# A change to a kernel

A Trainium2 kernel in raw Bass. Each change is traced through the code before it is run; then its result is given, and at the end why.

## The inputs

From the reference program:

~~~python
D_MODEL = 1024
BATCH = 1
SEQ = 512
DEPTH = 2
N_A_LAYERS = DEPTH // 2
N_B_LAYERS = DEPTH - N_A_LAYERS
D_FF = ((8 * D_MODEL // 3 + 255) // 256) * 256
N_FFN_PER_LAYER = 2
POOL_WINDOWS = (2, 4, 8, 16)
POOL_GROUPS = len(POOL_WINDOWS)
POOL_GROUP_DIM = D_MODEL // POOL_GROUPS
ATTN_GROUPS = ((128, 1), (512, 4), (2048, 16))
N_ATTN_GROUPS = len(ATTN_GROUPS)
HEAD_DIM = 64
HEADS_PER_GROUP = D_MODEL // (2 * HEAD_DIM)
QKV_WIDTH = N_ATTN_GROUPS * HEADS_PER_GROUP * HEAD_DIM
O_WIDTH = HEADS_PER_GROUP * HEAD_DIM
ROPE_THETA = 10000.0
N_NORMS_PER_LAYER = 6
RMS_EPS = 1e-6
NEG_BIG = -1e30
CTX_LEN = 256
GRID_W = 64
N_MIXERS = 4
GROUP_W = D_MODEL // N_MIXERS
D_MIX = GROUP_W * N_MIXERS
HG_DK = 64
HG_DV = 64
HG_HEADS = GROUP_W // HG_DV
HG_CHUNK = 64
GA_HEADS = GROUP_W // HEAD_DIM
GA_KV = GA_HEADS // 2
DF_V = 64
DF_QK = DF_V // 2
DF_HEADS = GROUP_W // DF_V
WN_HEADS = GROUP_W // HEAD_DIM
WN_KV = WN_HEADS // 2
WINDOW = 128
Q_BLOCK = 128
LN_EPS = 1e-5
def setup_inputs(seed=0):
    out = dict(first_inputs(seed))
    for name, value in second_inputs(seed + 1).items():
        if name != "x":
            out[name + "_2"] = value
    return out
def setup_inputs(seed=0):
    import zlib
    import numpy as np
    out = dict(_drawn_inputs(seed))
    spreads = {}
    factors = {'ctx_2': 8.0,
     'c_ctx_2': 4.564,
     'b_ada_2': 7.286,
     'hg_lb_logits_2': 8.0,
     'hg_norm_g_2': 8.0,
     'ga_q_norm_g_2': 8.0,
     'ga_k_norm_g_2': 8.0,
     'df_lambda_2': 8.0,
     'df_subln_g_2': 8.0,
     'wn_sink_2': 8.0}
    for name, (base, spread) in spreads.items():
        noise = np.random.default_rng([zlib.crc32(name.encode()), seed]).standard_normal(out[name].shape)
        drawn = base * np.exp(spread * noise) if base else spread * noise
        out[name] = __import__('jax').numpy.asarray(drawn.astype(out[name].dtype))
    for name, factor in factors.items():
        out[name] = (out[name] * factor).astype(out[name].dtype)
    return out
~~~

## The kernel

This version passes the check below. Parts that the changes do not touch are left out, as marked.

~~~python
import math
from contextlib import ExitStack, nullcontext
import numpy as np
import concourse.bass as bass
from concourse import mybir
from concourse.alu_op_type import AluOpType as ALU
F32 = mybir.dt.float32
F32R = mybir.dt.float32r
BF16 = mybir.dt.bfloat16
I32 = mybir.dt.int32
ACT = mybir.ActivationFunctionType
AX = mybir.AxisListType
# ... lines 13 to 15 left out
SEQ, CTX = 512, 256
# ... lines 17 to 20 left out
DEPTH = 2
EPS, LN_EPS = 1e-6, 1e-5
NEG = -1e30
HEAD = 64
A_WIN = (128, 128, 128)
A_DIL = (1, 4, 16)
A_HEADS = 8
GRID_W = 64
# ... lines 29 to 37 stand in the diff
NQ = TOK // P
LQ = SEQ // P
TILE = KC * P
RAW, SPLIT = 4, 2
PIECE = 2 * P
FOUR = 4 * P
GROUPS = DEPTH * 3 * D // FOUR
ADA_STAGES = (("pool",), ("ffn", 0, 1), ("ffn", 1, 0), ("dilated",), ("ffn", 1, 1))
# ... lines 46 to 59 left out
CON_WIDTHS = {"ident": P, "blk": P, "rot32": P, "invf": 1, "cnt": 4 * PAD, "sel": 4,
# ... lines 61 to 73 left out
def constants():
# ... lines 75 to 80 left out
        first = (d // 32) % 2 == 0
# ... lines 82 to 85 left out
    c["cnt"] = np.stack([np.broadcast_to(1.0 / np.minimum(np.arange(PAD) + 1, w), (P, PAD)) for w in POOL_WINDOWS], 1).reshape(P, -1)
# ... lines 87 to 94 left out
        first = ((p // h) % 2 == 0)[:, None]
# ... lines 96 to 148 left out
        for number, part in enumerate(FF_PARTS):
# ... lines 150 to 161 left out
        for what, m in POOL_TILES:
# ... lines 163 to 167 left out
        for hp, g, what in DILATED_TILES:
# ... lines 169 to 174 left out
        for what, a in MIXER_TILES:
# ... lines 176 to 200 left out
LOADED = [n for n, ada in enumerate(IS_ADA) if not ada]
# ... lines 202 to 215 left out
    before = [n for n in range(m) if (n in AHEAD) == (m in AHEAD) and (n in AHEAD or slot_of(n) == slot_of(m))]
# ... lines 217 to 224 left out
        e, step = b + 1, None
# ... lines 226 to 274 left out
        hp, g, what = fill
# ... lines 276 to 283 left out
        for _, (hp, g, what) in ends:
# ... lines 285 to 542 left out
        for step in some:
# ... lines 544 to 591 left out
        return first not in ("products", "step") or ("finish", ("i", SCANS[w // 2 % 2])) in steps
# ... lines 593 to 626 left out
    for number in range(2):
# ... lines 628 to 640 left out
        wait = 2 if a == 3 else 0
# ... lines 642 to 703 left out
    def take(self, name, k=1):
        at = self.n.get(name, 0)
        self.n[name] = at + k
        return at
# ... lines 708 to 714 left out
def build(nc, wts, par, con, tab, masks, levels, pos, x, ctx_in, out, spill, stop=None):
    ctx = ExitStack()
    with ctx:
        def sb(name, shape, dt=F32):
            return ctx.enter_context(nc.sbuf_tensor(name, shape, dt))
        def sem(name):
            return ctx.enter_context(nc.semaphore(name))
        raw = sb("raw", [P, RAW, TILE])
        wh = sb("wh", [P, SPLIT, TILE], F32R)
        wl = sb("wl", [P, SPLIT, TILE], F32R)
        xh = sb("xh", [P, KC, TOK], F32R)
        xl = sb("xl", [P, KC, TOK], F32R)
        ah = sb("ah", [P, KC * TOK], F32R)
# ... lines 728 to 741 left out
        rs = sb("rs", [P, SEQ])[:, :]
        ps = ctx.enter_context(nc.psum_tensor("ps", [P, 8, 512], F32))
        def weights_of(w, n, k, count=1):
            if n in AHEAD:
                return (xh if w is wh else xl)[:, k:k + count, SEQ:SEQ + P]
            return w[:, slot_of(n), k * P:(k + count) * P].rearrange("p (k c) -> p k c", c=P)
        def weight(w, n, k):
            return weights_of(w, n, k).rearrange("p k c -> p (k c)") if n not in AHEAD else (xh if w is wh else xl)[:, k, SEQ:SEQ + P]
# ... lines 750 to 775 left out
        pads = tb[:, 0:3 * (PAD + SEQ)].rearrange("p (s t) -> p s t", s=3)
        qkv1 = area(0, 12 * SEQ).rearrange("p (s w t) -> p s w t", s=4, w=3)
        fv3 = area(12 * SEQ, SEQ)
        pring3 = [area((13 + i) * SEQ, SEQ) for i in range(4)]
        lexp, rs_kv = area(17 * SEQ, SEQ), area(18 * SEQ, SEQ)
        mrow = lrow[:, 0:SEQ]
        cs1 = tb[:, 0:2 * SEQ].rearrange("p (s t) -> p s t", s=2)
        t1 = tb[:, 2 * SEQ:4 * SEQ].rearrange("p (s t) -> p s t", s=2)
        gains_in, ones_ready, const_in, cond_in = sem("gains_in"), sem("ones_ready"), sem("const_in"), sem("cond_in")
# ... lines 785 to 791 stand in the diff
        sq_ready, sq_used, rstd_ready = sem("sq_ready"), sem("sq_used"), sem("rstd_ready")
        act_own, dve_own = sem("act_own"), sem("dve_own")
        h0_out = sem("h0_out")
        d2p, d2a, a2d, a2p, p2d, p2a = (sem(n) for n in (
            "vector_to_tensor", "vector_to_scalar", "scalar_to_vector", "scalar_to_tensor",
            "tensor_to_vector", "tensor_to_scalar"))
        turns_full, turns_taken, roped, v_turned = sem("turns_full"), sem("turns_taken"), sem("roped"), sem("v_turned")
        s_full, max_ready, row_ready = sem("s_full"), sem("max_ready"), sem("row_ready")
        t_full, exps_ready, v_summed = sem("t_full"), sem("exps_ready"), sem("v_summed")
        rden_ready, o_taken = sem("rden_ready"), sem("o_taken")
        stored, tables_ready = sem("stored"), sem("tables_ready")
        ada_done = sem("ada_done")
        ada_taken = sem("ada_taken")
        sums_ready = sem("sums_ready")
        dist_ready, decay_ready, ops_ready = sem("dist_ready"), sem("decay_ready"), sem("ops_ready")
        turned, roped_hi = sem("turned"), sem("roped_hi")
        near_ready, far_ready, kdt_ready = sem("near_ready"), sem("far_ready"), sem("kdt_ready")
        step_full, state_ready = sem("step_full"), sem("state_ready")
        scores_full, negm_ready, scores_done = sem("scores_full"), sem("negm_ready"), sem("scores_done")
        scores_copied, table_in = sem("scores_copied"), sem("table_in")
        parts_ready, t0_ready, sq2_ready, head_rstd = sem("parts_ready"), sem("t0_ready"), sem("sq2_ready"), sem("head_rstd")
        fv_ready, v_ready, nlv_ready, aux_full, aux_done = sem("fv_ready"), sem("v_ready"), sem("nlv_ready"), sem("aux_full"), sem("aux_done")
        gate_in, gate_ready = sem("gate_in"), sem("gate_ready")
        den_given, shrink_in, shrunk, lnd_ready = sem("den_given"), sem("shrink_in"), sem("shrunk"), sem("lnd_ready")
        lcol_ready, lt_full, lrow_ready = sem("lcol_ready"), sem("lt_full"), sem("lrow_ready")
        st_full, exp_done, v_used, o_free = sem("st_full"), sem("exp_done"), sem("v_used"), sem("o_free")
        h_stored, h_back, q_silu, g_silu = sem("h_stored"), sem("h_back"), sem("q_silu"), sem("g_silu")
        i_in, i_turned, sv_ready, rms_in, rms_done = sem("i_in"), sem("i_turned"), sem("sv_ready"), sem("rms_in"), sem("rms_done")
        so_ready, so_turned, scan_out = sem("so_ready"), sem("so_turned"), sem("scan_out")
        sp_in, sp_done, sk_done = sem("sp_in"), sem("sp_done"), sem("sk_done")
        osq_ready, orms_full, orms_ready, orms_used = sem("osq_ready"), sem("orms_full"), sem("orms_ready"), sem("orms_used")
        late_full, late_taken = sem("late_full"), sem("late_taken")
        half_full, half_taken = sem("half_full"), sem("half_taken")
        block = ctx.enter_context(nc.Block())
# ... lines 826 to 832 stand in the diff
            return SEQ if layer == DEPTH - 1 and what in "qgm" else TOK
        PHASES = [("ffn", 0, 0), ("pool",), ("ffn", 0, 1), ("ffn", 1, 0), ("dilated",), ("ffn", 1, 1)]
        for layer in range(DEPTH):
            PHASES += [("ada", layer), ("mixers", layer), ("mix", layer)]
        PHASES = PHASES[:stop]
        H_TOTAL = KC * (1 + sum(p[0] in ("ffn", "pool", "dilated", "mix") for p in PHASES))
        t0, ta, tbuf = area(0, TOK), area(TOK, SEQ), area(TOK + SEQ, SEQ)
# ... lines 840 to 867 left out
        def of_unit(v, a, u, at=None):
            at, n = u["at"] if at is None else at, lanes_of(a)
# ... lines 870 to 957 left out
        def group_bank(g0, b):
            return (4 if g0 else 0) + b
        def pool_bank(m):
            return (m + 4) % 8
        def group_blocks(g0):
            return (0, 1, 2, 3) if g0 else (2, 3, 0, 1)
# ... lines 964 to 966 left out
        def _(sp):
# ... lines 968 to 978 left out
            for dst, src in ((cn[:, :], con), (area(0, NMASK), masks), (area(NMASK, NLEV), levels)):
                sp.dma_start(dst, src).then_inc(const_in, 16)
            sp.dma_start(hc[:, :, SEQ:TOK], ctx_in).then_inc(cond_in, 16)
            freed = {False: 0, True: 0}
            def load(n, src, slot_, i, per):
                ada = IS_ADA[n - RAW]
                sp.wait_ge(ada_done if ada else lo_done, i * per[ada] + (freed[ada] + 1))
                freed[ada] += 1
                sp.dma_start(raw[:, slot_, :], src).then_inc(raw_in[slot_], 16)
# ... lines 988 to 1007 left out
        def _(pool):
            c = Tally()
            def low_parts(n):
                for k in range(0, KC, PIECE // P):
                    src = raw[:, LOADED[n] % RAW, k * P:k * P + PIECE]
                    if n in AHEAD:
                        src = src.rearrange("p (k c) -> p k c", c=P)
# ... lines 1015 to 1018 left out
                ins.then_inc(lo_done, 1)
# ... lines 1020 to 1051 left out
            def mixers(layer):
                for step, *at in mixer_steps(layer):
# ... lines 1054 to 1058 left out
                    elif step == "rope":
# ... lines 1060 to 1062 left out
                        pool.tensor_tensor(lo[:, 0:SEQ], ta, hi[:, 0:SEQ].bitcast(F32), ALU.subtract).then_inc(parts_ready, 1)
            def add_square(k):
# ... lines 1065 to 1068 left out
                pool.tensor_tensor(sq_sum, sq_sum, sq[:, k % 2, :], ALU.add).then_inc(sq_used, 1)
            used = 2
            for name, *rest in PHASES:
# ... lines 1072 to 1083 left out
                if name == "pool":
                    c.take("part ready", KC)
                    def part_low(k):
                        pool.wait_ge(part_hi, c.take("part") + 1)
                        pool.tensor_tensor(alk(k), tt[:, k % 2, :], ahk(k).bitcast(F32), ALU.subtract).then_inc(a_ready, 1)
# ... lines 1089 to 1101 left out
        def _(act):
            c = Tally()
            def own(ins):
                c.take("own")
                ins.then_inc(act_own, 1)
                act.wait_ge(act_own, c.at("own"))
# ... lines 1108 to 1113 left out
            def hi(n):
                if n < NS:
                    at = LOADED[n]
                    act.wait_ge(raw_in[at % RAW], 16 * (at // RAW + 1))
                    src = raw[:, at % RAW, :]
                    if n in AHEAD:
                        act.activation(weights_of(wh, n, 0, KC), src.rearrange("p (k c) -> p k c", c=P), ACT.Copy).then_inc(hi_done, 1)
                    else:
                        act.activation(wh[:, slot_of(n), :], src, ACT.Copy).then_inc(hi_done, 1)
            def tile():
                n = c.take("tile")
                act.wait_ge(tile_done, n + 1)
                if n - 1 in ENTRIES:
                    return n
                if n in ENTRIES:
                    act.wait_ge(tile_done, n + 2)
                    hi(n + 3)
                for later in rounded_next(n):
                    hi(later)
                return n
# ... lines 1134 to 1136 left out
            def loop_tiles(n0, blocks, after):
                for b, times, step in even_runs(n0 + 2, blocks):
                    with turns(act, times) as i:
                        for j in range(4):
                            n = n0 + 4 * b + j
                            at = LOADED[n + 2]
                            act.wait_ge(tile_done, i * 4 + (n + 1))
                            act.wait_ge(raw_in[at % RAW], i * (16 * step // RAW) + 16 * (at // RAW + 1))
                            act.activation(wh[:, slot_of(n + 2), :], raw[:, at % RAW, :], ACT.Copy).then_inc(hi_done, 1)
# ... lines 1146 to 1155 left out
            def rstd(bank, to=None):
                own(act.activation(bank, bank, ACT.Ln, bias=eps_c, scale=1.0 / D))
                act.activation(bank if to is None else to, bank, ACT.Exp, scale=-0.5).then_inc(rstd_ready, 1)
# ... lines 1159 to 1186 left out
            def ffn(layer, i):
# ... lines 1188 to 1196 left out
                for number, part in enumerate(FF_PARTS):
# ... lines 1198 to 1220 left out
                    act.wait_ge(taken, n + 5)
                    f_square(m)
                f_rstd(rs if ("ffn", layer, i) == ADA_LOOP else None)
            def pool():
                h_parts("pool")
                c.take("x", KC)
                def part_high(k):
# ... lines 1228 to 1240 stand in the diff
                    act.wait_ge(taken, n + 5)
                    f_square(m)
                f_rstd()
                act.dma_start(t1[:, 1, :].bitcast(I32), pos).then_inc(cond_in, 16)
            def dilated():
                h_parts("dilated")
                def kv_high_parts():
# ... lines 1248 to 1318 left out
            def sums(w, stage):
# ... lines 1320 to 1458 left out
        def _(pe):
# ... lines 1460 to 1479 left out
            def whole(n, out_, kn, hi, lo, low_count, last_part=None):
# ... lines 1481 to 1483 left out
                pe.wait_ge(lo_done, low_count)
# ... lines 1485 to 1490 left out
            def quarter_terms(outs, n, part, kn, hi, lo, cols):
                terms = [(wh, x_, k) for k in range(kn) for x_ in (hi, lo)] + [(wl, hi, k) for k in range(kn)]
                for at in range(part * len(terms) // 4, (part + 1) * len(terms) // 4):
                    w, x_, k = terms[at]
                    if at == 2 * kn:
                        pe.wait_ge(lo_done, n + 1)
# ... lines 1497 to 1502 left out
            def tiles_loop(n0, times, kn, hi, lo, last_part):
                with pe.Fori(0, times) as i:
                    for j in range(4):
# ... lines 1506 to 1508 left out
                        whole(n, ps[:, n % 4, 0:SEQ], kn, hi, lo, i * 4 + (n + 1), last_part if j == 0 else None).then_inc(tile_done, 1)
            def chunks(k, kn, hi, lo, last_part=None):
                tiles_loop(c.take("tile", k // 4 * 4), k // 4, kn, hi, lo, last_part)
                for j in range(k % 4):
                    n = high_tile()
                    pe.wait_ge(taken, n + 1)
                    whole(n, ps[:, n % 4, 0:SEQ], kn, hi, lo, n + 1).then_inc(tile_done, 1)
            def tile():
                n = c.take("tile")
                pe.wait_ge(lo_done, n + 1)
                return n
# ... lines 1520 to 1534 left out
            def down_and_ada(part, last_part):
                n0, g0 = c.take("tile", KC), c.take("ada group", 2)
                with pe.Fori(0, 2) as i:
                    for j in range(4):
# ... lines 1539 to 1541 left out
                        whole(n, ps[:, n % 4, 0:SEQ], part, a_hi, a_lo, i * 4 + (n + 1), last_part if j == 0 else None).then_inc(tile_done, 1)
                        pe.wait_ge(raw_in[at % RAW], i * 32 + 16 * (at // RAW + 1))
                        if j == 0:
                            pe.wait_ge(ada_taken, i + (g0 + 1))
                        ada_tile(at, j, 6)
            def ada_beside(n0, k):
                at, j = LOADED[n0 + (2 if n0 in AHEAD else 1)] + 1 + k, k % GROUP_TILES
                pe.wait_ge(raw_in[at % RAW], 16 * (at // RAW + 1))
                if j == 0:
                    if k == 0:
                        pe.wait_ge(ada_taken, c.at("ada group") + 1)
                    c.take("ada group")
                ada_tile(at, j, 6 + k // GROUP_TILES)
            def turn_ada():
# ... lines 1556 to 1558 left out
                pe.wait_ge(ada_taken, c.at("ada group") + 1)
# ... lines 1560 to 1566 left out
            a_hi = lambda k, at: ahk(k)
            a_lo = lambda k, at: alk(k)
            def norm_sum(src, start, stop):
                pe.matmul(ps[:, 4 + (c.at("norm") - 1) % 2, :], ones, src, start=start, stop=stop).then_inc(sq_used, 1)
# ... lines 1571 to 1586 left out
            def first_two_tiles(tiles, with_squares=False, lag=0):
                n0, x0, h0_ = c.take("tile", 2), c.take("x", KC), c.take("part hi", KC)
                pe.wait_ge(lo_done, n0 + 1)
                def part(j, k):
                    bb, rr = tiles[j]
                    if j == 1 and k == 0:
                        pe.wait_ge(lo_done, n0 + 2)
                    ins = mm3([ps[:, b, 0:w] for b, (_, w) in zip(bb, rr)], n0 + j, k, m_hi, m_lo, rr, k == 0, k == KC - 1)
                    if k == KC - 1:
                        ins.then_inc(tile_done, 1)
                for k in range(KC + lag):
                    if k < KC:
# ... lines 1599 to 1605 left out
                        for out_, run_ in zip(outs, rr):
                            ins = pe.matmul(out_, weight(wh, n0, k), m_lo(k, run_), start=False, stop=k == KC - 1)
                        if k == KC - 1:
                            ins.then_inc(tile_done, 1)
# ... lines 1610 to 1618 left out
            def enter(banks_):
                n0, x0, h0_ = c.take("tile", len(banks_)), c.take("x", KC), c.take("part hi", KC)
                def third(k):
                    if k == 0:
                        pe.wait_ge(lo_done, n0 + 3)
                    high_low_weights(n0 + 2, banks_[2], k)
                    return low_chunk(n0 + 2, banks_[2], k)
                pe.wait_ge(lo_done, n0 + 1)
                for k in range(ADA_FIRST):
                    ada_beside(n0, k)
                for k in range(KC):
                    pe.wait_ge(part_hi, h0_ + k + 1)
                    high_low_weights(n0, banks_[0], k)
                    if k == 0:
                        pe.wait_ge(lo_done, n0 + 2)
# ... lines 1634 to 1641 left out
                    for j in range(2):
                        ins = low_chunk(n0 + j, banks_[j], k)
                        if k == KC - 1:
                            ins.then_inc(tile_done, 1)
                sum_squares()
                if len(banks_) == 3:
                    for k in range(KC - THIRD_LAG, KC):
                        ins = third(k)
                    ins.then_inc(tile_done, 1)
            def high_low_weights(n, bank, k):
                for w, first in ((wh, k == 0), (wl, False)):
                    pe.matmul(ps[:, bank, :], weight(w, n, k), x_hi(k, 0), start=first, stop=False)
            def low_chunk(n, bank, k):
                return pe.matmul(ps[:, bank, :], weight(wh, n, k), x_lo(k, 0), start=False, stop=k == KC - 1)
# ... lines 1656 to 1664 left out
            def ffn(layer, i):
# ... lines 1666 to 1670 left out
                for number, part in enumerate(FF_PARTS):
# ... lines 1672 to 1674 left out
                    if part != FF_PARTS[-1]:
                        if has_ada_loop(number, layer, i):
                            down_and_ada(part, last_part)
                        else:
                            chunks(KC, part, a_hi, a_lo, last_part)
                for m in range(KC):
# ... lines 1681 to 1684 left out
                    whole(n, ps[:, n % 4, :], part, a_hi, a_lo, n + 1, last_part if m == 0 else None).then_inc(tile_done, 1)
# ... lines 1686 to 1688 left out
            def pool():
                settle()
                first_two_chunks()
                a0, x0 = c.take("a", KC), c.take("x", KC)
                c.take("part hi", 2 * KC)
                for what, g0 in POOL_TILES[3:]:
                    n = high_tile()
                    if what == "in":
                        pe.wait_ge(taken, n + 1)
# ... lines 1698 to 1715 stand in the diff
                    n = high_tile()
                    for number, k in enumerate(order):
                        if m == 0:
                            pe.wait_ge(x_ready, x0 + number + 1)
                        high_terms([ps[:, pool_bank(m), :]], n, k, a_hi, a_lo, [0], number == 0)
                    pe.wait_ge(lo_done, n + 1)
                    for number, k in enumerate(order):
                        ins = low_term([ps[:, pool_bank(m), :]], n, k, a_hi, [0], number == KC - 1)
                    ins.then_inc(tile_done, 1)
                f_norm()
                turn_ada()
            def dilated():
                n0 = c.at("tile")
                rows_of = [slice(HEAD * h, HEAD * (h + 1)) for h in range(2)]
                def quarter(fill, part):
# ... lines 1731 to 1744 left out
                    hi, lo = (x_hi, x_lo) if what == "q" else (a_hi, a_lo)
                    if fill == (0, 0, "k"):
                        if part == 0:
                            pe.wait_ge(lo_done, n + 1)
# ... lines 1749 to 1752 left out
                    if part == 3:
                        ins.then_inc(tile_done, 1)
# ... lines 1755 to 1760 left out
                def finish(fill):
                    hp, g, what = fill
                    bank = turns_bank()
                    pe.wait_ge(taken, n0 + DILATED_TILES.index(fill) + 5)
                    if what == "v":
                        for i in range(LQ):
                            ins = pe.transpose(ps[:, bank, i * P:(i + 1) * P], fv3[:, i * P:(i + 1) * P], ident)
                    else:
                        ins = pe.matmul(ps[:, bank, :], const("rot32"), slot(hp, g, what), start=True, stop=True)
                    ins.then_inc(turns_full, 1)
                def scores(hp, u):
# ... lines 1772 to 1776 left out
                    for i in range(4):
# ... lines 1778 to 1780 left out
                        for lane, r in enumerate(rows_of):
# ... lines 1782 to 1792 left out
                def rows(hp, g):
                    bank = turns_bank()
                    pe.wait_ge(max_ready, c.at("dilated scores"))
                    for t in range(4):
                        ins = pe.transpose(ps[:, bank, t * P:(t + 1) * P], lexp[:, t * P:(t + 1) * P], ident)
# ... lines 1798 to 1853 left out
                for m in range(0, KC, 2):
                    n, bb = pair()
                    for b, k in [(b, k) for k in range(4) for b in range(2)] if m == 0 else [(b, k) for b in range(2) for k in range(4)]:
# ... lines 1857 to 1862 left out
                        if k == 3:
                            ins.then_inc(tile_done if b else half_full, 1)
                f_norm()
            def wide(hi, lo, n_tok=TOK):
# ... lines 1867 to 1870 left out
                ins.then_inc(tile_done, 1)
# ... lines 1872 to 1933 left out
            def mixers(layer):
# ... lines 1935 to 1938 left out
                def quarter(fill, part):
                    if fill in EARLY[:2]:
                        return
                    n, cols, bank = c.at("tile"), runs(tokens(fill[0], layer)), fill_bank(fill, layer)
# ... lines 1943 to 1951 left out
                    if part == 3:
                        ins.then_inc(tile_done, 1)
# ... lines 1954 to 2057 left out
            def mix(layer):
# ... lines 2059 to 2073 left out
                for m in range(KC):
                    n, late0 = c.at("tile"), c.take("late")
                    if m % 4 == 0:
                        pe.wait_ge(lo_done, n + 1)
# ... lines 2078 to 2088 left out
                    if m % 4 == 3:
                        ins.then_inc(tile_done, 1)
# ... lines 2091 to 2107 left out
        def _(dve):
            c = Tally()
            def own(ins):
                c.take("own")
                ins.then_inc(dve_own, 1)
                dve.wait_ge(dve_own, c.at("own"))
# ... lines 2114 to 2123 left out
            def tile():
                n = c.take("tile")
                dve.wait_ge(tile_done, n + 1)
                return n
            def took(ins, n):
                ins.then_inc(taken, 1)
                dve.wait_ge(taken, n + 5)
# ... lines 2131 to 2137 left out
            def modulated_low(k):
# ... lines 2139 to 2141 left out
                dve.tensor_tensor(xl[:, k, 0:TOK], x_slot(k), xh[:, k, 0:TOK].bitcast(F32), ALU.subtract).then_inc(x_ready, 1)
# ... lines 2143 to 2147 left out
            def add_square(m):
                n = c.take("sq")
                if 0 < m < KC - 1:
                    dve.wait_ge(sq_ready, n + 1)
                    dve.tensor_tensor(sq_sum, sq_sum, sq[:, n % 2, :], ALU.add).then_inc(sq_used, 1)
                    dve.wait_ge(sq_used, n)
            def x_low(k, gain):
                dve.wait_ge(part_hi, c.take("part hi") + 1)
                dve.scalar_tensor_tensor(xl[:, k, 0:SEQ], hc[:, k, 0:SEQ], gain(k), xh[:, k, 0:SEQ].bitcast(F32), ALU.mult, ALU.subtract).then_inc(x_ready, 1)
# ... lines 2157 to 2180 left out
            def down_loop(first, with_ada=False):
                n0 = c.take("tile", KC)
                with dve.Fori(0, KC // 4) as i:
                    for j in range(4):
                        n = n0 + j
                        dst = fo[:, bass.ds(i * 4 + j, 1), :].rearrange("p a t -> p (a t)")
                        src = ps[:, n % 4, :]
                        dve.wait_ge(tile_done, i * 4 + (n + 1))
                        if first:
                            dve.tensor_copy(dst, src).then_inc(taken, 1)
                        else:
                            dve.tensor_tensor(dst, dst, src, ALU.add).then_inc(taken, 1)
# ... lines 2193 to 2197 left out
                if with_ada:
                    c.take("ada group", 2)
                dve.wait_ge(taken, n0 + KC + 4)
            def gates_and_lambdas():
                own(dve.tensor_tensor(lt[:, 0:4], col("lb", 4, 4), col("lb", 0, 4), ALU.subtract))
# ... lines 2203 to 2206 left out
                own(dve.tensor_tensor(lnlb, lt[:, 0:4], lt[:, 8:12], ALU.subtract))
                own(dve.tensor_tensor(ln1lb, lt[:, 4:8], lt[:, 8:12], ALU.subtract))
                for l in range(DEPTH):
                    for a in range(2):
                        one = col("dfl", (l * 4 + 2 * a) * 32, 32)
                        own(dve.tensor_tensor(one, one, col("dfl", (l * 4 + 2 * a + 1) * 32, 32), ALU.mult))
                        own(dve.tensor_reduce(lt[:, 16 + 2 * l + a:17 + 2 * l + a], one, AX.X, ALU.add))
                signal(d2a, "d2a")
                get(a2d, "a2d")
                for l in range(DEPTH):
                    lam_init = 0.8 - 0.6 * math.exp(-0.3 * l)
                    own(dve.tensor_tensor(lamc[:, l:l + 1], lt[:, 17 + 2 * l:18 + 2 * l], lt[:, 16 + 2 * l:17 + 2 * l], ALU.subtract))
                    own(dve.tensor_scalar(lamc[:, l:l + 1], lamc[:, l:l + 1], -lam_init, None, ALU.add))
                    own(dve.tensor_scalar(col("dfg", l), col("dfg", l), 1.0 - lam_init, None, ALU.mult))
            def take_rows():
                for b in (6, 7):
                    g = c.take("ada group")
                    dve.wait_ge(ada_done, GROUP_TILES * (g + 1))
                    dve.tensor_copy(rows_of(g), ps[:, b, 0:FOUR // 2]).then_inc(ada_taken, 1)
            def ada_rows_in():
                get(p2d, "p2d")
                first, upto = c.at("ada turned"), c.at("ada group")
                m = c.take("ada turned", upto - first) * 4
                n = 4 * (upto - first)
                own(dve.tensor_tensor(ada_all[:, m:m + n, :], ps[:, 7, FOUR // 2:FOUR // 2 + 2 * n].rearrange("p (m s) -> p m s", s=2),
                                      col("bada", m, n).unsqueeze(2).to_broadcast([P, n, 2]), ALU.add))
            def ada_terms():
                ada_rows_in()
                own(dve.tensor_scalar(ada[:, :, KC:2 * KC, :], ada[:, :, KC:2 * KC, :], 1.0, None, ALU.add))
                for s in range(2):
                    shift, b = ada[:, 1, 0:KC, s], lt[:, 0:KC]
                    own(dve.tensor_tensor(b, col("lnb", 0, KC), ada[:, 1, KC:2 * KC, s], ALU.mult))
                    own(dve.tensor_tensor(shift, shift, b, ALU.add))
                own(dve.tensor_scalar(col("lnb", 0, KC), col("lnb", 0, KC), ALPHA, None, ALU.mult))
            def ffn_phase(layer, i):
# ... lines 2242 to 2250 left out
                for number, part in enumerate(FF_PARTS):
                    n0 = c.take("tile", 2 * part)
                    s0, o0, a0 = c.take("sil", part), c.take("own", 3 * part), c.take("a", part)
                    with dve.Fori(0, part // 2) as it:
                        for j in range(2):
                            hi = ah[:, bass.ds(it * (2 * SEQ) + j * SEQ, SEQ)]
                            lo = al[:, bass.ds(it * (2 * SEQ) + j * SEQ, SEQ)]
                            dve.wait_ge(tile_done, it * 4 + (n0 + 2 * j + 1))
                            dve.tensor_tensor(sil[:, j, :], ps[:, (n0 + 2 * j) % 4, :], r, ALU.mult).then_inc(taken, 1)
                            up = ps[:, (n0 + 2 * j + 1) % 4, :]
                            dve.wait_ge(tile_done, it * 4 + (n0 + 2 * j + 2))
# ... lines 2262 to 2267 left out
                            dve.tensor_tensor(lo, up, hi.bitcast(F32), ALU.subtract).then_inc(a_ready, 1)
# ... lines 2269 to 2273 left out
                for m in range(KC):
# ... lines 2275 to 2277 left out
                    took(dve.tensor_tensor(fo[:, m, :], fo[:, m, :], ps[:, n % 4, :], ALU.add), n)
                    if (layer, i) == (0, 1) and m < 6:
                        for part in ANGLE_PARTS[m]:
                            angles(part)
                add_square(KC - 1)
                if (layer, i) == (1, 0):
                    dve.wait_ge(h0_out, 32)
                add_f(norm_gain(layer, 4 * i + 1), *X_AFTER[layer, i])
# ... lines 2286 to 2298 stand in the diff
                                                           ahk(2 * m + b).bitcast(F32), ALU.mult, ALU.subtract)
                            ins.then_inc(x_ready, 1)
                        dve.wait_ge(x_ready, x0 + c.at("pool x") + 4)
# ... lines 2302 to 2333 stand in the diff
                        add_square(m - 1)
                    n = tile()
                    took(dve.tensor_copy(fo[:, m, :], ps[:, pool_bank(m), :]), n)
                add_square(KC - 1)
                add_f(norm_gain(0, 3), "ffn", 0, 1)
            def divide_round(t, u, v):
                own(dve.tensor_scalar(u, t, MAGIC, None, ALU.add))
                own(dve.tensor_scalar(v, u, MAGIC, None, ALU.subtract))
            def angles(m):
# ... lines 2343 to 2350 left out
                if part == 0:
                    own(dve.tensor_scalar(u, ang, 1.0 / (2 * math.pi), 0.25 if s == 0 else 0.0, ALU.mult, ALU.add))
                    divide_round(u, v, u)
                elif part == 1:
                    own(dve.scalar_tensor_tensor(v, u, -C1, ang, ALU.mult, ALU.add))
                    own(dve.scalar_tensor_tensor(v, u, -C2, v, ALU.mult, ALU.add))
                else:
                    own(dve.scalar_tensor_tensor(v, u, -C3, v, ALU.mult, ALU.add))
                    if s == 0:
                        own(dve.tensor_scalar(v, v, math.pi / 2, None, ALU.add))
                    give(dve.tensor_scalar(v, v, PI_IN, -PI_IN, ALU.min, ALU.max), d2a, "d2a")
            def dilated():
                n0 = c.at("tile")
                def take(hp, g, what):
                    before = 3 * hp + g - 4
                    if before >= 0 and what == "q":
                        dve.wait_ge(v_summed, before // 3 * 4 + UNITS_OF[before % 3][-1] + 1)
                    n = tile()
                    bank = ps[:, n % 2, :]
                    if what == "v":
                        took(dve.tensor_tensor(fv3.rearrange("p (r a) -> p r a", r=A_DIL[g]), by_class(bank, g), by_class(rs_kv, g), ALU.mult), n)
                        return
                    took(dve.tensor_tensor(slot(hp, g, what), bank, rs if what == "q" else rs_kv, ALU.mult), n)
                    own(dve.tensor_tensor(t1[:, 0, :], slot(hp, g, what), cs1[:, 0, :], ALU.mult))
                def finish(fill):
                    hp, g, what = fill
                    m = c.take("turns")
                    bank = ps[:, 2 + m % 2, :]
                    dve.wait_ge(turns_full, m + 1)
                    if what == "v":
                        dve.tensor_copy(slot(*fill), bank).then_inc(turns_taken, 1)
# ... lines 2382 to 2384 left out
                    dve.tensor_tensor(t1[:, 1, :], bank, cs1[:, 1, :], ALU.mult).then_inc(turns_taken, 1)
                    dve.wait_ge(turns_taken, m + 1)
                    dst = slot(*fill).rearrange("p (r a) -> p r a", r=A_DIL[g])
                    dve.tensor_tensor(dst, by_class(t1[:, 0, :], g), by_class(t1[:, 1, :], g), ALU.add).then_inc(roped, 1)
# ... lines 2389 to 2398 left out
                def rows(hp, g):
                    m = c.take("turns")
                    bank = ps[:, 2 + m % 2, :]
                    dve.wait_ge(turns_full, m + 1)
                    if g == 0:
                        ins = dve.tensor_copy(mrow, bank)
                    else:
                        z = by_class(mrow, g)
                        ins = dve.tensor_tensor(z, z.bitcast(F32), bank.rearrange("p (r a) -> p r a", r=A_DIL[g]), ALU.min)
# ... lines 2408 to 2417 left out
                def kv_low(*some):
                    for k in some:
                        dve.wait_ge(part_hi, c.take("part hi") + 1)
                        dve.scalar_tensor_tensor(alk(k), h0(k), col("kv", k), ahk(k).bitcast(F32), ALU.mult, ALU.subtract).then_inc(a_ready, 1)
# ... lines 2422 to 2473 left out
            def take(w, p):
                layer, hp, way, s, t, full, n = scan_of(w, p)
                dve.wait_ge(turned, s + 1)
                if full:
                    if s:
                        dve.wait_ge(step_full, s)
                    dve.tensor_tensor(scanned, ps[:, 6:8, 0:NSCAN], lev[:, way].unsqueeze(1).to_broadcast([P, 2, NSCAN]), ALU.mult).then_inc(far_ready, 1)
                    dve.wait_ge(far_ready, n + 1)
                    dve.tensor_reduce(lows, lowp, AX.X, ALU.add).then_inc(near_ready, 1)
                elif s:
                    dve.wait_ge(step_full, s)
                dve.tensor_copy(kdt, kd_bank).then_inc(kdt_ready, 1)
            def update(w, p):
                layer, hp, way, s, t, full, n = scan_of(w, p)
                dve.wait_ge(step_full, s + 1)
                if full:
                    dst = so[:, t * P:(t + 1) * P].rearrange("p (h d) -> p h d", h=2)
# ... lines 2491 to 2494 left out
                dve.scalar_tensor_tensor(state, state, sd[:, s % 4:s % 4 + 1], state_bank, ALU.mult, ALU.add).then_inc(state_ready, 1)
                dve.wait_ge(state_ready, s + w + 2)
            def sums(w, stage):
# ... lines 2498 to 2534 left out
            def scan_rms(layer, hp):
# ... lines 2536 to 2538 left out
                dve.tensor_reduce(hs_of(layer), t3, AX.X, ALU.add).then_inc(rms_in, 1)
# ... lines 2540 to 2557 left out
            def fill_take(a, layer, what):
                n_tok = tokens(what, layer)
                n = tile()
                src = banks(fill_bank((what, a), layer), n_tok)
# ... lines 2562 to 2626 left out
            def mixers(layer):
# ... lines 2628 to 2664 left out
                def shift(a):
# ... lines 2666 to 2668 left out
                    dve.tensor_tensor(shrink[:, near_], negm[:, near_], negm[:, ctx_], ALU.subtract).then_inc(shrink_in, 1)
                    if a in (0, 4):
                        own(dve.memset(lcol, 0.0))
                def math_(a):
# ... lines 2673 to 2680 left out
                    dve.tensor_tensor(den2[:, near_], den2[:, near_], shrink[:, near_], ALU.add).then_inc(den_given, 1)
# ... lines 2682 to 2690 left out
                    dve.tensor_tensor(to[:, :, :, 1], of(nr), of(hcol[:, 0:cols].bitcast(F32)), ALU.subtract).then_inc(lcol_ready, 1)
# ... lines 2692 to 2719 left out
                run_ = dict(quarter=quarter, finish=finish, rope=lambda f: rope(f[1], f[0]), scores=scores, shift=shift, math=math_, keep=keep, end=end, y=mixed, table_in=table, operands=operands, take=take, update=update,
                            sums=sums, rms=lambda hp: scan_rms(layer, hp), turn=lambda hp: turn(layer, hp), out=lambda hp: scan_end(layer, hp))
# ... lines 2722 to 2724 left out
            def mix(layer):
# ... lines 2726 to 2741 left out
                for k in range(KC):
                    hv = hc[:, k, :][:, 0:n]
                    c.take("d2a")
                    dve.scalar_tensor_tensor(hv, banks(4, n), -1.0 / D, hv, ALU.mult, ALU.add).then_inc(d2a, 1)
# ... lines 2746 to 2809 left out
~~~

## The check

Each version is built for the chip and then run in the instruction-level simulator with its race detector on. The run must end, and the outputs must be finite and agree with the reference within bounds. A version can fail by a data race, a semaphore race, a deadlock, NaN or inf, wrong values, a read of memory that it has not written, or a refusal by the build. The simulator fills memory that was never written with NaN and refuses most reads of bytes that still belong to an earlier tile.

## Change 1, to the kernel above

~~~diff
--- before.py
+++ after.py
@@ -29,9 +29,8 @@
 POOL_WINDOWS = (2, 4, 8, 16)
 PAD = 16
 X_AFTER = {(0, 0): ("pool",), (0, 1): ("ffn", 1, 0), (1, 0): ("dilated",), (1, 1): ("ada", 0)}
-LAST_IN = (0, 1)
 ANGLE_PARTS = ((0,), (1, 2), (3,), (4,), (5,), (6,))
-POOL_READY = {2: 6, 3: 2, 1: 6, 0: 8}
+POOL_READY = {2: 4, 3: 2, 1: 6, 0: 8}
 POOL_TILES = [("in", 6), ("in", 7), ("in", 4), ("in", 5), ("in", 2), ("in", 3), ("in", 0), ("in", 1), ("group", 2), ("group", 0)]
 LEVELS = 7
 ALPHA = (2.0 * DEPTH) ** 0.25
@@ -785,7 +784,7 @@
         x_in = [sem(f"x_in{k}") for k in range(KC)]
         raw_in = [sem(f"raw_in{s}") for s in range(RAW)]
         hi_done, lo_done = sem("hi_done"), sem("lo_done")
-        tile_done = sem("tile_done")
+        tile_done, block_done = sem("tile_done"), sem("block_done")
         taken = sem("taken")
         sil_ready, a_ready, x_ready, h_ready = sem("sil_ready"), sem("a_ready"), sem("x_ready"), sem("h_ready")
         part_ready, part_hi = sem("part_ready"), sem("part_hi")
@@ -826,7 +825,6 @@
         def runs(n):
             return [(0, SEQ), (SEQ, CTX)] if n == TOK else [(0, n)]
         flat = ps[:, :, :].rearrange("p b n -> p (b n)")
-        bank_pads = flat[:, 4 * 512:4 * 512 + 3 * (PAD + SEQ)].rearrange("p (s t) -> p s t", s=3)
         def banks(b, n):
             return flat[:, b * 512:b * 512 + n]
         def tokens(what, layer):
@@ -1228,13 +1226,18 @@
                     act.wait_ge(part_ready, c.take("part") + 1)
                     act.activation(ahk(k), tt[:, k % 2, :], ACT.Copy).then_inc(part_hi, 1)
                 for number, (what, m) in enumerate(POOL_TILES):
-                    tile()
+                    if what == "in":
+                        tile()
                     if number == 0:
                         h_rstd("pool")
                     for k in pool_parts_after(number):
                         part_high(k)
                     if what == "group":
-                        for b in group_blocks(m):
+                        for place, b in enumerate(group_blocks(m)):
+                            if place < 3:
+                                act.wait_ge(block_done, c.take("block") + 1)
+                            else:
+                                tile()
                             act.activation(ahk(2 * m + b), ps[:, group_bank(m, b), :], ACT.Copy, scale=col("pscale", 2 * m + b)).then_inc(part_hi, 1)
                 for m in range(KC):
                     n = tile()
@@ -1698,18 +1701,17 @@
                         whole(n, ps[:, n % 4, :], KC, x_hi, x_lo, n + 1).then_inc(tile_done, 1)
                         continue
                     pe.wait_ge(taken, n + (3 if g0 == 0 else 1))
-                    for b in group_blocks(g0):
+                    pe.wait_ge(lo_done, n + 1)
+                    for number, b in enumerate(group_blocks(g0)):
                         g, m = g0 + b // 2, b % 2
                         if m == 0:
                             pe.wait_ge(a_ready, a0 + POOL_READY[g])
                         for k in range(2):
-                            for x_, first in ((a_hi, k == 0), (a_lo, False)):
-                                pe.matmul(ps[:, group_bank(g0, b), :], weight(wh, n, (b // 2) * 4 + m * 2 + k), x_(2 * g + k, 0), start=first, stop=False)
-                    pe.wait_ge(lo_done, n + 1)
-                    for b in group_blocks(g0):
-                        g, m = g0 + b // 2, b % 2
-                        for k in range(2):
-                            ins = pe.matmul(ps[:, group_bank(g0, b), :], weight(wl, n, (b // 2) * 4 + m * 2 + k), a_hi(2 * g + k, 0), start=False, stop=k == 1)
+                            for w, x_ in ((wh, a_hi), (wh, a_lo), (wl, a_hi)):
+                                ins = pe.matmul(ps[:, group_bank(g0, b), :], weight(w, n, (b // 2) * 4 + m * 2 + k), x_(2 * g + k, 0),
+                                                start=k == 0 and x_ is a_hi and w is wh, stop=k == 1 and w is wl)
+                        if number < 3:
+                            ins.then_inc(block_done, 1)
                     ins.then_inc(tile_done, 1)
                 order = [2 * g0 + b for what, g0 in POOL_TILES if what == "group" for b in group_blocks(g0)]
                 for m in range(KC):
@@ -2286,13 +2288,12 @@
             def pool():
                 own(dve.memset(pads[:, :, 0:PAD], 0.0))
                 wait_rs()
-                own(dve.memset(bank_pads[:, :, 0:PAD], 0.0))
                 c.take("a", KC)
                 x0, a0, number = c.take("x", KC), c.at("a") - KC, 0
                 part0 = c.take("part ready", KC)
                 for what, m in POOL_TILES:
-                    n = tile()
                     if what == "group":
+                        c.take("tile")
                         for b in group_blocks(m):
                             dve.wait_ge(part_hi, c.take("part hi") + 1)
                             ins = dve.scalar_tensor_tensor(alk(2 * m + b), ps[:, group_bank(m, b), :], col("pscale", 2 * m + b),
@@ -2302,32 +2303,25 @@
                         c.take("pool x", 4)
                         dve.sem_inc(taken, 1)
                         continue
+                    n = tile()
                     w = POOL_WINDOWS[m // 2]
-                    in_bank = m not in LAST_IN
+                    bank, u = ps[:, n % 4, :], pads[:, 0, PAD:]
                     dve.wait_ge(part_ready, part0 + number)
-                    if in_bank:
-                        dve.tensor_tensor(bank_pads[:, 0, PAD:], ps[:, n % 4, :], rs, ALU.mult)
-                    took(dve.tensor_tensor(pads[:, 0, PAD:], ps[:, n % 4, :], rs, ALU.mult), n)
-                    step, src = 1, 0
-                    while step < w:
-                        dst = 1 if src != 1 else 2
-                        shifted = pads[:, src, PAD - step:PAD + SEQ - step]
-                        if in_bank:
-                            if 2 * step < w:
-                                dve.tensor_tensor(pads[:, dst, PAD:], bank_pads[:, src, PAD:], shifted, ALU.add)
-                            own(dve.tensor_tensor(bank_pads[:, dst, PAD:], bank_pads[:, src, PAD:], shifted, ALU.add))
-                        else:
-                            own(dve.tensor_tensor(pads[:, dst, PAD:], pads[:, src, PAD:], shifted, ALU.add))
-                        src, step = dst, 2 * step
+                    dve.tensor_tensor(u, bank, rs, ALU.mult)
+                    own(dve.tensor_tensor(bank, bank, rs, ALU.mult))
+                    shifted = pads[:, 0, PAD - (w if w > 2 else 1):][:, 0:SEQ]
+                    if w > 2:
+                        own(dve.tensor_tensor_scan(bank, bank, shifted, 0.0, ALU.add, ALU.subtract))
+                    else:
+                        own(dve.tensor_tensor(bank, bank, shifted, ALU.add))
                     t = tt[:, m % 2, :]
                     if number >= 2:
                         dve.wait_ge(a_ready, a0 + number - 1)
                     number += 1
                     c.take("part hi")
-                    sums = (bank_pads if in_bank else pads)[:, src, :]
-                    own(dve.scalar_tensor_tensor(t[:, PAD:], sums[:, 2 * PAD:], 1.0 / w, pads[:, 0, 2 * PAD:], ALU.mult, ALU.subtract))
+                    own(dve.scalar_tensor_tensor(t[:, PAD:], bank[:, PAD:], 1.0 / w, pads[:, 0, 2 * PAD:], ALU.mult, ALU.subtract))
                     cnt = const("cnt")[:, (m // 2) * PAD:(m // 2 + 1) * PAD]
-                    own(dve.tensor_tensor(t[:, 0:PAD], sums[:, PAD:2 * PAD], cnt, ALU.mult))
+                    took(dve.tensor_tensor(t[:, 0:PAD], bank[:, 0:PAD], cnt, ALU.mult), n)
                     dve.tensor_tensor(t[:, 0:PAD], t[:, 0:PAD], pads[:, 0, PAD:2 * PAD], ALU.subtract).then_inc(part_ready, 1)
                 for m in range(KC):
                     if m:
~~~

### Trace

1. The diff, in order.
 - Constants: `LAST_IN` goes; `POOL_READY[2]` falls from 6 to 4.
 - A new semaphore, `block_done`; the PSUM view `bank_pads` (banks 4 to 7) goes.
 - ScalarE `pool()`: `tile()` runs first only for "in" tiles. For "group" tiles the first three blocks wait on `block_done` and the fourth calls `tile()`. It writes `ahk(2 * m + b)`.
 - TensorE: `lo_done` is waited for before the blocks. Each block runs all six matmuls in one pass, and blocks 0 to 2 increment `block_done`.
 - VectorE: the memset of `bank_pads` goes. Group tiles take a count without a wait on `tile_done`. "in" tiles compute the window sum in the tile's own bank `n % 4` with a scan, and `took` moves to the end.

2. `POOL_READY[2]: 4`. Parts follow the order 6, 7, 4, 5, 2, 3, 0, 1, so chunks 6 and 7 make count 2, chunks 4 and 5 count 4, chunks 2 and 3 count 6, chunks 0 and 1 count 8. Group 2 needs chunks 4 and 5, hence 4. Did the old 6 protect something? It held the writes to banks 4 to 7 until the six tiles that used `bank_pads` were finished. That view is gone, and the work now sits in banks 0 to 3. The value 4 covers the data.

3. `block_done` counts. TensorE increments under `if number < 3`, giving 1, 2, 3 for group 2 and 4, 5, 6 for group 0. ScalarE waits with `c.take("block") + 1`, giving 1 to 6 in the same order. One engine alone increments it, so no foreign increment can meet a wait. The fourth block's last matmul goes to `tile_done`, which the fourth place's `tile()` meets. Each engine still counts ten pool tiles, so the tallies agree.

4. Could the new order hang? On ScalarE the `part_high` loop of a group tile now comes before its wait for the group, which adds no wait to it. TensorE's earlier `pe.wait_ge(lo_done, n + 1)` needs the low weights of that tile, rounded after an earlier "in" tile. The queue order of the low parts is left out, but the printed `part_low` waits only on `part_hi`, fed by VectorE's "in" work, which does not depend on the groups. No cycle shows in the printed lines.

5. The VectorE window sum. For w = 16, `shifted` starts at `pads[:, 0, 0:]`, so the scan computes state + u[t] - u[t-16], with the zeroed pad for t < 16; that is the sliding sum. For w = 4 it starts at column 12, and likewise for 8. For w = 2 it takes the add branch with offset 1. The scan has one PSUM input (`bank`), one SBUF input and an fp32 PSUM output. The Trainium skill's PSUM page allows one PSUM tensor input per VectorE instruction and 4-byte writes, so the operands are legal.

6. `u` is written without its own wait, then read through `shifted`. The instruction between, `own(dve.tensor_tensor(bank, bank, rs, ALU.mult))`, is waited on first, and the VectorE page says one intervening op removes the stale read. The next tile's write of `u` comes after `dve.wait_ge(part_ready, part0 + number)`, which the last reader of `pads[:, 0]` increments. Closed.

7. Bank reuse of "in" tiles. `took` is now on the `cnt` multiply, the last access to `bank`; the earlier ones are waited on through `own`. TensorE refills the bank only after `taken` reaches `n + 1`, four tiles later. Group 0 writes banks 0 to 3 after `taken >= n + 3`. With the offset of 4 seen in `dve.wait_ge(taken, n + 5)`, that is tile n - 2, the last "in" tile. Closed.

8. PSUM in the groups. Group 2's blocks lie in banks 4, 5, 6, 7. ScalarE reads bank 4 after `block_done` 1 while TensorE writes bank 5: different banks. VectorE reads bank 4 after `part_hi`, hence after ScalarE. No bank conflict there.

9. SBUF in the groups: where does ScalarE write, and does TensorE still read it? The write is `act.activation(ahk(2 * m + b), ...)`. For group 2, m = 2 and b = 0, so the target is `ahk(4)`. TensorE reads `x_(2 * g + k, 0)` with `g = g0 + b // 2` and `a_hi = lambda k, at: ahk(k)`:
 - block b = 0: g = 2, reads `ahk(4)`, `ahk(5)`;
 - block b = 1: g = 2, reads `ahk(4)`, `ahk(5)`;
 - blocks b = 2 and 3: g = 3, read `ahk(6)`, `ahk(7)`.
 The write of `ahk(4)` waits for `block_done` 1 only, the end of block 0. Block 1 is issued right behind it and reads `ahk(4)` again, for both the `wh` and `wl` terms.

10. Does another wait order the write after block 1? Before place 0 ScalarE has the remaining `part_high` calls, which wait on `part_ready` from VectorE, and then `block_done`. Neither depends on block 1. In the old code `tile()` stood before the whole loop, so `tile_done` covered all four blocks; that wait now comes at place 3. Nothing replaces it.

11. The same holds further on. Place 2 writes `ahk(6)` after `block_done` 3 while block 3 still reads `ahk(6)`. Place 1 writes `ahk(5)` after block 1, when its readers are finished. VectorE writes `alk(4)` after the first `part_hi`, while block 1's `(wh, a_lo)` matmuls read it; its removed wait on `tile()` had covered this only through ScalarE. In group 0, with order 2, 3, 0, 1, place 0 writes `ahk(2)` while block 3 (g = 1) still reads it. Every group has this pattern.

12. Ranking. The unordered write of `ahk(4)` against block 1's read exists on every schedule, because no semaphore connects the two. A race detector should meet it in the first group tile, before any output is compared. Values could also be spoiled, since one ScalarE activation can overlap six matmuls, but that comes later. The other places closed. The forecast is a data race in SBUF on `ahk` between ScalarE and TensorE.

Verdict before the run: it fails with a data race (chance of passing: 4 in 100).

### Result

The version failed with a data race.

~~~text
RaceCondition: Single-core race (core 0)
WRITE(ah) without proper synchronization with prior op READ(ah) which is PE instruction #1828, but this WRITE is only synchronized with PE instructions through #1825.
Prior Instruction I-7306 :  PE Matmult out=[dt.float32@ps_set+2560:[[4096, 128], [1, 512]]] in=[dt.float32r@ah_set+2048:[[6144, 128], [1, 512]], dt.float32r@wl_set+1280:[[2048, 128], [1, 128]]] start_tensor_calc=False stop_tensor_calc=False tile_size=(128, 128) tile_position=(0, 0) 
Current Instruction I-2752 : ACT Activation wait:S[block_done]>=1 out=[dt.float32r@ah_set+2048:[[6144, 128], [1, 512]]] in=[dt.float32@ps_set+2048:[[4096, 128], [1, 512]], 0, dt.float32@pr_set+108:[[488, 128], [1, 1]], 0] func=ActivationFunctionType.Copy  update:S[part_hi]++1
~~~

## Trying a fix

Step 9 found it: `ah_set+2048` is `ahk(4)`, written after `block_done` 1, through PE #1825, while block 1's #1828 (bank 5, `wl`) still reads it. Step 11's other places share it. Each pair's writes must wait for both its blocks.

~~~diff
--- before.py
+++ after.py
@@ -1235,7 +1235,7 @@
                     if what == "group":
                         for place, b in enumerate(group_blocks(m)):
-                            if place < 3:
+                            if place == 0:
                                 act.wait_ge(block_done, c.take("block") + 1)
-                            else:
+                            elif place == 2:
                                 tile()
                             act.activation(ahk(2 * m + b), ps[:, group_bank(m, b), :], ACT.Copy, scale=col("pscale", 2 * m + b)).then_inc(part_hi, 1)
@@ -1711,5 +1711,5 @@
                                 ins = pe.matmul(ps[:, group_bank(g0, b), :], weight(w, n, (b // 2) * 4 + m * 2 + k), x_(2 * g + k, 0),
                                                 start=k == 0 and x_ is a_hi and w is wh, stop=k == 1 and w is wl)
-                        if number < 3:
+                        if number == 1:
                             ins.then_inc(block_done, 1)
                     ins.then_inc(tile_done, 1)
~~~

Places 0 and 1 now write after both readers of their chunks, and places 2 and 3 after the whole tile. `alk` follows through `part_hi`. `block_done` rises to 1 and 2, matching two waits, and `tile()` still runs once per group tile. The remaining risk is a fault the race hid: the in-place bank multiply behind the unwaited write of `u`, the scan's rounding, or the changed queue order. These look sound in the printed lines. Chance of passing: 85 in 100.

The patched version passed the check.

The run confirms that the patched version is free of the race in the simulator; it was not run on a chip. The patch cures the fault: places 0 and 1 wait for the pair's two blocks, places 2 and 3 for the tile. It gives up the overlap of ScalarE's write for a pair's first block with the second block's matmuls. The printed code shows no other place to mend.

## Why change 1 failed

The rule comes from the code: ScalarE may overwrite a chunk of `ah` only after every matmul that reads its old contents, and the blocks of one pair read the same two chunks. Before the change, ScalarE's `tile()` ahead of the block loop gave that order. A chip would be exposed too: the Trainium skill's architecture page calls unsynchronised concurrent access to the same memory a real hazard.

The trace in hindsight. Steps 9 and 10 decided it.

Step 11 is false in "its removed wait on `tile()` had covered this only through ScalarE". VectorE ran its own `n = tile()` before the group branch, whose `dve.wait_ge(tile_done, n + 1)` covered `alk` directly. The `alk` hazard that the step names is sound by the code but no run reported it. The patched version does not have it, since VectorE waits on `part_hi`, which now follows both readers.

The patched version keeps the scan, the bank reuse and the lowered `POOL_READY`, so those doubts close for the simulator. Step 4 rested partly on left-out lines about the low parts.

To carry over. When a wait on a whole tile is split into waits per block and the result is written over the inputs, list every later block that still reads the overwritten chunk, not only the block whose output is being copied.
